# A change to a kernel

A Trainium2 kernel in raw Bass. Each change is traced through the code before it is run; then its result is given, and at the end why.

## The inputs

From the reference program:

~~~python
D_MODEL = 1024
BATCH = 1
SEQ = 128
DEPTH = 2
DEC_BATCH = 1
DEC_SEQ = 256
PAST_LEN = 128
GRID_W = 64
D_CONV = 512
CONV_WIDTH = 31
N_HEADS_B = 4
HEAD_DIM_B = 64
D_ATTN = N_HEADS_B * 2 * HEAD_DIM_B
D_IN_EVEN = 2 * D_CONV + 3 * D_ATTN
D_MIX_OUT = D_CONV + D_ATTN
N_FOURIER_GROUPS = 4
N_EXPERT_GROUPS = 4
EXPERTS_PER_GROUP = 4
N_EXPERTS = N_EXPERT_GROUPS * EXPERTS_PER_GROUP
TOP_K_IN_GROUP = 2
D_EXPERT = 512
ROPE_BASE = 10000.0
Q_BLOCK = 128
N_ATTN_LAYERS = (DEPTH + 1) // 2
N_FOURIER_LAYERS = DEPTH // 2
EPS = 1e-6
kernel_name = 'hybrid_diffusion_conv_diffattn_fnet_hmoe_step'
~~~

The reference program's inputs, by name, type and shape:

~~~text
x_prompt: float32 [1, 128, 1024]
x_sample: float32 [1, 256, 1024]
cache_k: float32 [1, 1, 128, 4, 128]
cache_v: float32 [1, 1, 128, 4, 128]
c: float32 [1, 1024]
c_ctx: float32 [1024]
w_mod: float32 [2, 1024, 6144]
b_mod: float32 [2, 6144]
norm1_g: float32 [2, 1024]
norm2_g: float32 [2, 1024]
w_in_even: float32 [1, 1024, 2560]
conv_w: float32 [1, 31, 512]
conv_b: float32 [1, 512]
conv_ln_g: float32 [1, 512]
conv_ln_b: float32 [1, 512]
lambda_q1: float32 [1, 64]
lambda_k1: float32 [1, 64]
lambda_q2: float32 [1, 64]
lambda_k2: float32 [1, 64]
subln_g: float32 [1, 128]
w_out_even: float32 [1, 1024, 1024]
w_fnet: float32 [1, 1024, 1024]
w_router_group: float32 [2, 1024, 4]
b_router_group: float32 [2, 4]
w_router_expert: float32 [2, 1024, 16]
b_router_expert: float32 [2, 16]
w_gate_exp: float32 [2, 16, 1024, 512]
w_up_exp: float32 [2, 16, 1024, 512]
w_down_exp: float32 [2, 16, 512, 1024]
final_norm_g: float32 [1024]
~~~

## The kernel

This version passes the check below. Parts that the changes do not touch are left out, as marked.

~~~python
import numpy as np
import concourse.bass as bass
from concourse import mybir
from contextlib import ExitStack
D = 1024
TOK = 384
TB = 3
NE = 16
SLOTS = 2 * TOK
F = 512
UNIT = 2048
RAW, SPL = 6, 3
SPLM = 4
PAD = 15
TAPS = 31
ZS = 2 * PAD + 128
ZL = ZS + 256 + PAD
CL = ZL - 2 * PAD
EPS = 1e-6
BIG = 100000.0
WIN, WOUT, MOE0, WF, MOE1, END = 0, 10, 14, 110, 114, 210
# ... lines 22 to 32 left out
C_ID, C_TRI, C_ONE = 0, 128, 256
C_COS, C_SIN = 384, 448
C_J4, C_J16 = 512, 516
C_EP = 548
C_P = 599
# ... lines 38 to 44 stand in the diff
    c[:, C_ID:C_ID + 128] = np.eye(128)
    c[:, C_TRI:C_TRI + 128] = p[:, None] < p[None, :]
# ... lines 47 to 78 left out
def build(nc, x_prompt, x_sample, cache_k, cache_v, c, c_ctx, w_mod, b_mod, norm1_g, norm2_g, w_in_even,
# ... lines 80 to 87 left out
    with ctx:
        def sem(name):
            return ctx.enter_context(nc.semaphore(name))
        at = [16512]
        def place(name, words, dt=f32, shape=None, over=None):
            off = over if over is not None else at[0]
            if over is None:
                at[0] += -(-4 * words // 32) * 32
            return nc.alloc_sbuf_tensor_at(name, [128] + list(shape or [words]), dt, offset=off)
# ... lines 97 to 103 left out
        hTh = place("hTh", 3 * D, f32r, [8, TOK])
        hTl = place("hTl", 3 * D, f32r, [8, TOK])
        kT = place("kT", 2048, f32, [4, 512], over=o_th)
        pA = place("pA", 768, f32, [2, 384], over=o_th + 8192)
        qT = place("qT", 1536, f32, [4, TOK], over=o_tl)
        wT = place("wT", 768, f32, [2, 384], over=o_tl + 6144)
        pB = place("pB", 768, f32, [2, 384], over=o_tl + 9216)
        o_par = at[0]
        par = place("par", 6 * D, f32, [3, 2, D])
# ... lines 113 to 118 stand in the diff
        o_s = at[0]
        vt = place("vt", 1536, f32, [3, 512])
        zpad = place("zpad", 4 * ZL, f32, [4, ZL])
        conv = place("conv", 4 * CL, f32, [4, CL])
        sig = place("sig", 768, f32, [2, TOK])
        end_s = at[0]
        rtmp = place("rtmp", 2048, f32, [4, 512], over=o_par)
# ... lines 126 to 142 left out
        cst = place("cst", C_N)
# ... lines 144 to 146 left out
        cwr = place("cwr", 512)
        mrow2 = place("mrow2", 512, f32, [2, 256], over=o_cwr)
        cw = place("cw", 128, f32, [4, 32])
        lnb = place("lnb", 1024, f32, [2, 512])
        o_lamv = at[0]
# ... lines 152 to 158 stand in the diff
        wrh = place("wrh", 160, f32r, [8, 20])
        wrl = place("wrl", 160, f32r, [8, 20])
        brt = place("brt", 40, f32, [2, 20])
        small = place("small", 160)
# ... lines 163 to 168 left out
        ps = ctx.enter_context(nc.psum_tensor("ps", [128, 8, 512], f32))
        ident = cst[:, C_ID:C_ID + 128]
# ... lines 171 to 175 left out
        ysl = nc.dram_tensor("ysl", [SLOTS, D], f32).ap()
        s_raw = [sem(f"raw_loaded{i}") for i in range(RAW)]
        s_hi, s_lo, s_unit = sem("unit_rounded"), sem("unit_split"), sem("unit_used")
        s_cst, s_small, s_yin, s_cT = sem("consts_in"), sem("small_in"), sem("y_in"), sem("cond_in")
# ... lines 180 to 186 stand in the diff
        s_tp, s_th, s_tl = sem("transposed"), sem("t_hi"), sem("t_lo")
        s_sig, s_z, s_qkv = sem("sigmoid"), sem("glu"), sem("qkv_out")
        s_zp, s_rope = sem("pads_zero"), sem("rope")
        s_cwt, s_cw = sem("taps_transposed"), sem("taps_ready")
        s_cach, s_kv = sem("cache_in"), sem("kv_stored")
# ... lines 192 to 198 stand in the diff
        s_wrin, s_wrh, s_wrl, s_lg = sem("router_in"), sem("router_hi"), sem("router_lo"), sem("logits")
        s_lgT, s_lgc = sem("logits_T"), sem("logits_T_copied")
        s_mx = sem("largest_count")
        s_rg, s_re, s_sel, s_cum, s_route = sem("gate_in"), sem("gate_exp"), sem("selected"), sem("counted"), sem("routed")
        s_xsc, s_xtp, s_xth, s_xtl = sem("x_scattered"), sem("x_transposed"), sem("x_hi"), sem("x_lo")
        s_xg = [sem(f"x_gathered{i}") for i in range(2)]
        s_sg, s_hid, s_htp, s_hth, s_htl = sem("silu_gate"), sem("hidden"), sem("hid_transposed"), sem("hid_hi"), sem("hid_lo")
        s_yev, s_ysc = sem("y_evac"), sem("y_scattered")
# ... lines 207 to 224 left out
        def _(sp):
# ... lines 226 to 236 left out
            def overflow_loads(l):
# ... lines 238 to 240 left out
                with sp.If(cnt > 128):
                    sp.wait_ge(s_unit, (MOE0, MOE1)[l] + 6 * NE)
                    for b in (1, 2):
                        with sp.Fori(0, NE) as e:
                            for u in range(6):
                                n0 = 6 * NE * (b - 1)
                                if u == 0:
                                    sp.wait_ge(O["i"], e + (17 * (b - 1) + 1))
                                if u >= 2:
                                    sp.wait_ge(O["u"], e * 6 + (n0 + u - 1))
                                sp.dma_start(wov[:, u % 2, :], expert_src(l, e, u)).then_inc(O["w"][u % 2], 16)
            def mod_loads(q0, q1):
                for q in range(q0, q1):
                    m, c, kp = q // 12, q % 12 // 4, q % 4
                    c0 = 3 * D * (m % 2) + D * c
# ... lines 256 to 262 stand in the diff
                load(ring(WIN + j), win[:, :, 256 * col:256 * col + 256], k=8)
            mod_loads(12, 32)
# ... lines 265 to 268 left out
            for l, base in enumerate((MOE0, MOE1)):
# ... lines 270 to 286 left out
                if l == 0:
                    mod_loads(46, 48)
# ... lines 289 to 294 stand in the diff
        def overflow_pool(pool, l):
            O = OV[l]
            pool.wait_ge(s_mx, l + 1)
            cnt = pool.value_load(mxi[0:1, 0:1], min_val=0, max_val=TOK)
            with pool.If(cnt > 128):
                for b in (1, 2):
                    with pool.Fori(0, NE) as e:
                        n0 = NE * (b - 1)
# ... lines 303 to 313 left out
        def _(pool):
            n = [0]
            def link(ins):
                n[0] += 1
                ins.then_inc(s_pch, 1)
                pool.wait_ge(s_pch, n[0])
            def root(out, in_, tmp, scale, w, done):
                link(nc.gpsimd.tensor_scalar(tmp, in_, scale, EPS, ALU.mult, ALU.add))
# ... lines 322 to 335 stand in the diff
            pool.dma_start(lnb[:, 1, :], conv_ln_b[0].partition_broadcast(128)).then_inc(s_yin, 16)
            pool.dma_start(sub[:], subln_g[0].partition_broadcast(128)).then_inc(s_yin, 16)
            for l in range(2):
                pool.dma_start(brt[:, l, 0:4], b_router_group[l].partition_broadcast(128)).then_inc(s_yin, 16)
                pool.dma_start(brt[:, l, 4:20], b_router_expert[l].partition_broadcast(128)).then_inc(s_yin, 16)
            nc.gpsimd.memset(zpad[:], 0.0).then_inc(s_zp, 1)
# ... lines 342 to 346 left out
            def finish(m):
# ... lines 348 to 350 left out
                gain = (norm1_g, norm2_g)[s][l].rearrange("(x n) -> x n", n=128)
                bias = b_mod[l, 3 * D * s:3 * D * (s + 1)].rearrange("(x n) -> x n", n=128)
# ... lines 353 to 364 left out
            for l in range(2):
                pool.wait_ge(s_cst, 16)
                pool.wait_ge(s_sq, 6 * l + 3)
                root(small[:, 3:6], small[:, 0:3], small[:, 6:9], 1.0 / D, 3, s_rstd)
                if l == 0:
# ... lines 370 to 399 stand in the diff
                    root(small[:, 57:60], small[:, 48:54].rearrange("p (t s) -> p s t", s=2)[:, 1, :], small[:, 60:63], 1.0, 3, s_rsz)
                finish(2 * l + 1)
                pool.wait_ge(s_mdone, 32 * l + 16)
                if l == 0:
                    pool.wait_ge(s_tp, 6)
                else:
                    pool.wait_ge(s_h, 9)
# ... lines 407 to 466 left out
        def _(pe):
            def mm(out, a, b, start, stop):
                return nc.tensor.matmul(out, a, b, start=start, stop=stop)
# ... lines 470 to 475 left out
            def unit(g, k):
                return (H[:, g % SPL, :].rearrange("p (k n) -> p k n", k=k),
                        L[:, g % SPL, :].rearrange("p (k n) -> p k n", k=k))
# ... lines 479 to 484 stand in the diff
                for k in range(2):
                    for j in range(4):
# ... lines 487 to 502 stand in the diff
            def project(g0, n0):
                for j in range(4):
                    wait_unit(g0 + j)
                    if j >= 2:
                        pe.wait_ge(s_yo, n0 + j - 1)
                    wh, wl = unit(g0 + j, 8)
                    for t in range(TB):
                        for k in range(8):
                            c0 = slice(128 * t, 128 * t + 128)
# ... lines 512 to 539 stand in the diff
                    def qkv_unit(j, b):
                        wait_unit(WIN + j)
                        wh, wl = unit(WIN + j, 8)
                        for t in range(TB):
                            for k in range(8):
                                c0 = slice(128 * t, 128 * t + 128)
# ... lines 546 to 577 stand in the diff
                    def scores(u):
                        t, hd = divmod(u, 4)
# ... lines 580 to 605 left out
                    for u in range(12):
                        if u + 1 < 12:
                            scores(u + 1)
                        for q in range(12 + 20 * u // 12, 12 + 20 * (u + 1) // 12):
# ... lines 610 to 615 stand in the diff
                        for cc in range(4):
                            last = nc.tensor.transpose(ps[:, t, 128 * cc:128 * cc + 128], conv[:, cc, c0:c0 + 128], ident)
                        last.then_inc(s_ztp, 1)
                    def cat_ready(t):
                        if t == 0:
                            pe.wait_ge(s_zn, 3)
                            pe.wait_ge(s_on, 1)
# ... lines 623 to 629 stand in the diff
                    pe.wait_ge(s_pev, 9)
# ... lines 631 to 660 left out
                if l == 0:
# ... lines 662 to 668 stand in the diff
                    last = mm3(ps[0:20, 6, 0:TOK], wrh[:, k, :], wrl[:, k, :], hTh[:, k, :], hTl[:, k, :], False, k == 7)
                last.then_inc(s_lgT, 1)
                pe.wait_ge(s_lgc, l + 1)
                for t in range(TB):
# ... lines 673 to 677 left out
                tri, one = cst[:, C_TRI:C_TRI + 128], cst[:, C_ONE:C_ONE + 128]
# ... lines 679 to 756 left out
                with pe.If(cnt > 128):
                    for b in (1, 2):
                        with pe.Fori(0, NE) as e:
                            n0 = NE * (b - 1)
# ... lines 761 to 790 left out
        def overflow_act(act, l):
# ... lines 792 to 794 left out
            with act.If(cnt > 128):
                for b in (1, 2):
                    with act.Fori(0, NE) as e:
                        n0 = NE * (b - 1)
# ... lines 799 to 811 left out
        def _(act):
            def split(g, i=None):
                n = 16 * (ring(g) // RAW + 1)
                act.wait_ge(s_raw[ring(g) % RAW], n if i is None else i * 16 + n)
                if WF <= g < WF + SPL:
                    act.wait_ge(s_unit, WF)
                elif g >= SPL:
                    act.wait_ge(s_unit, g - SPL + 1 if i is None else i * 6 + (g - SPL + 1))
                nc.scalar.activation(H[:, g % SPL, :], raw[:, ring(g) % RAW, :], ACT.Copy).then_inc(s_hi, 1)
            def squares(added=None):
                for t in range(TB):
                    if added is not None:
                        act.wait_ge(s_gu, added + t + 1)
                    nc.scalar.activation(h[:, t, :], y[:, t, :], ACT.Square, accum_out=small[:, t:t + 1]).then_inc(s_sq, 1)
            def t_hi(r):
                for t in range(TB):
                    act.wait_ge(s_tp, 3 * r + t + 1)
                    for b in range(2):
                        nc.scalar.activation(hTh[:, 4 * b:4 * b + 4, 128 * t:128 * t + 128],
                                             ps[:, 2 * t + b, :].rearrange("p (k n) -> p k n", k=4), ACT.Copy).then_inc(s_th, 1)
            def f_hi(q):
                act.wait_ge(s_s2, q + 1)
                for oc in range(2):
                    nc.scalar.activation(hTh[:, 2 * q + oc, :], ps[:, 4 + 2 * (q % 2) + oc, 0:TOK], ACT.Copy).then_inc(s_fh, 1)
# ... lines 836 to 851 stand in the diff
                    act.wait_ge(s_mxs[ci % 2], 32 * (ci // 2))
                nc.scalar.activation(mrow2[:, ci % 2, :], ps[:, bank, 0:256], ACT.Copy).then_inc(s_pev, 1)
                act.wait_ge(s_pev, ci + 1)
                for cond in range(2):
                    act.dma_start(modx[ci // 3, cond, D * (ci % 3):D * (ci % 3) + D].rearrange("(j n) -> j n", j=4),
                                  quads(mrow2[:, ci % 2, :], cond)).then_inc(s_mxs[ci % 2], 16)
            def count(n, i, by):
                return n if i is None else i * (2 * by) + n
            def split_unit(l, n, i=None):
# ... lines 861 to 863 left out
                if n < SPLM:
                    act.wait_ge(s_unit, base if l == 0 or n == SPL else base - 2 + n)
                    if n == SPL:
                        act.wait_ge(s_h, 6 * l + 6)
                else:
                    act.wait_ge(s_unit, count(base + n - SPLM + 1, i, 6))
# ... lines 870 to 881 stand in the diff
                            act.wait_ge(s_z, 2)
                        nc.scalar.activation(sig[:], ps[:, b:b + 2, 0:TOK], ACT.Sigmoid).then_inc(s_sig, 1)
# ... lines 884 to 899 stand in the diff
                        act.wait_ge(s_atp, j + 1)
                        nc.scalar.activation(dst, ps[:, j, :].rearrange("p (k n) -> p k n", k=4), ACT.Copy).then_inc(s_aT, 1)
                    def exps(u):
# ... lines 903 to 906 left out
                        for cc in range(2):
                            nc.scalar.activation((pA, pB)[u % 2][:, cc, 0:nk], ps[:, 2 * (u % 2) + cc, 0:nk], ACT.Exp,
                                                 bias=small[:, 64 + 2 * u + cc:65 + 2 * u + cc], scale=0.125,
                                                 accum_out=small[:, 88 + 2 * u + cc:89 + 2 * u + cc]).then_inc(s_p, 1)
                    exps(0)
                    for u in range(12):
                        t, hd = divmod(u, 4)
# ... lines 914 to 919 stand in the diff
                        act.wait_ge(s_wtp, u + 1)
                        if u >= 2:
                            act.wait_ge(s_pv, u - 1)
                        nc.scalar.activation(wT[:, u % 2, 0:n], ps[:, 4 + u % 2, 0:n], ACT.Copy).then_inc(s_wT, 1)
# ... lines 924 to 1111 left out
        def _(dve):
            n = [0]
            def link(ins):
                n[0] += 1
                ins.then_inc(s_dch, 1)
                dve.wait_ge(s_dch, n[0])
            def rest(g, i=None):
                dve.wait_ge(s_hi, g + 1 if i is None else i * 6 + (g + 1))
                nc.vector.tensor_tensor(L[:, g % SPL, :], raw[:, ring(g) % RAW, :], H[:, g % SPL, :].bitcast(f32),
                                        ALU.subtract).then_inc(s_lo, 1)
            def count(n, i, by):
                return n if i is None else i * (2 * by) + n
            def rest_unit(l, n, i=None):
                base = (MOE0, MOE1)[l]
                dve.wait_ge(s_hi, count(base + n + 1, i, 6))
                a, b = hi_lo(n, 1)
                nc.vector.tensor_tensor(b[:, 0, :], raw[:, ring(base + n) % RAW, :], a[:, 0, :].bitcast(f32),
# ... lines 1129 to 1135 stand in the diff
                                            hTh[hs].bitcast(f32), ALU.subtract).then_inc(s_tl, 1)
            def mod():
                dve.wait_ge(s_bmod, 128)
                dve.wait_ge(s_plain, 4)
                nc.vector.tensor_tensor(mrt[:, 0, :], ps[:, 6, 0:256], bz[:, 0, :], ALU.add).then_inc(s_mrow, 1)
                dve.wait_ge(s_plain, 8)
# ... lines 1142 to 1157 stand in the diff
                for t in range(TB):
                    cond = min(t, 1)
                    link(nc.vector.scalar_tensor_tensor(out=h[:, t, :], in0=y[:, t, :], scalar=small[:, 3 + t:4 + t],
                                                        in1=par[:, 1, cond, :], op0=ALU.mult, op1=ALU.mult))
                    nc.vector.tensor_tensor(h[:, t, :], h[:, t, :], par[:, 0, cond, :], ALU.add).then_inc(s_h, 1)
            def project(g0):
                dve.wait_ge(s_gate, 16 if g0 == WOUT else 48)
                for j in range(4):
                    dve.wait_ge(s_unit, g0 + j + 1)
                    c0 = slice(256 * j, 256 * j + 256)
                    for t in range(TB):
                        ins = nc.vector.tensor_tensor(tmp3[:, t, :], ps[:, 4 * (j % 2) + t, 0:256], par[:, 2, min(t, 1), c0], ALU.mult)
# ... lines 1170 to 1179 left out
                    if j == 0:
                        rest(g0 + SPL)
                    elif g0 == WF:
                        rest_unit(1, j - 1)
# ... lines 1184 to 1218 stand in the diff
                                                    ALU.mult).then_inc(s_z, 1)
# ... lines 1220 to 1237 stand in the diff
                        b = 2 * (u % 2)
                        link(nc.vector.tensor_reduce(out=small[:, 112 + 2 * u:114 + 2 * u], in_=ps[:, b:b + 2, 0:nk], axis=AX.X,
                                                     op=ALU.max, negate=True))
                        nc.vector.tensor_scalar(small[:, 64 + 2 * u:66 + 2 * u], small[:, 112 + 2 * u:114 + 2 * u], 0.125, None,
                                                ALU.mult).then_inc(s_nm, 1)
                    neg_max(0)
                    for u in range(12):
# ... lines 1245 to 1249 left out
                        rs = small[:, 136 + 2 * u:138 + 2 * u]
                        link(nc.vector.reciprocal(rs, small[:, 88 + 2 * u:90 + 2 * u]))
                        link(nc.vector.tensor_scalar(rs[:, 1:2], rs[:, 1:2], lams[:, 5:6], None, ALU.mult))
# ... lines 1253 to 1260 stand in the diff
                        link(nc.vector.bn_stats(rt[:, 6 * t:6 * t + 6], ps[:, t, :]))
                        nc.vector.bn_aggr(small[:, 48 + 2 * t:50 + 2 * t], rt[:, 6 * t:6 * t + 6]).then_inc(s_zv, 1)
                    link(nc.vector.tensor_scalar(sub[:], sub[:], 1.0 - LAM_INIT, None, ALU.mult))
# ... lines 1264 to 1362 left out
                for t in range(TB):
# ... lines 1364 to 1369 left out
                    nc.vector.tensor_tensor(y[:, t, :], y[:, t, :], gb[:], ALU.add).then_inc(s_gu, 1)
                dve.wait_ge(s_gu, 3 * l + 3)
                nc.vector.memset(rt[:, 719:720], 0.0).then_inc(s_y, 1)
            dve.wait_ge(s_par, 112)
            for t in range(TB):
# ... lines 1375 to 1381 stand in the diff
        "w_out_even", "w_fnet", "w_router_group", "b_router_group", "w_router_expert", "b_router_expert",
        "w_gate_exp", "w_up_exp", "w_down_exp", "final_norm_g"]
# ... lines 1384 to 1401 left out
~~~

## The check

Each version is built for the chip and then run in the instruction-level simulator with its race detector on. The run must end, and the outputs must be finite and agree with the reference within bounds. A version can fail by a data race, a semaphore race, a deadlock, NaN or inf, wrong values, a read of memory that it has not written, or a refusal by the build. The simulator fills memory that was never written with NaN and refuses most reads of bytes that still belong to an earlier tile.

## Change 1, to the kernel above

~~~diff
--- before.py
+++ after.py
@@ -38,7 +38,7 @@
 C_HALF = 602
 C_SC = 618
 C_N = 619
-W_IN_ORDER = (2, 0, 4, 5, 6, 7, 3, 1, 8, 9)
+W_IN_ORDER = (2, 0, 3, 1, 4, 5, 6, 7, 8, 9)
 def constants():
     c = np.zeros((128, C_N), np.float32)
     p = np.arange(128)
@@ -113,6 +113,8 @@
         mrt = place("mrt", 768, f32, [3, 256], over=o_par + 16 * D)
         bz = place("bz", 1024, f32, [4, 256], over=o_par + 20 * D)
         cat = place("cat", 3 * D, f32, [3, D], over=o_par)
+        hf = place("hf", 3 * D, f32, [8, TOK], over=o_par)
+        prod = place("prod", 2 * CL, f32, [2, CL], over=o_par + 8 * D)
         ck = place("ck", 512, over=o_par + 12 * D)
         cv = place("cv", 512, over=o_par + 12 * D + 2048)
         wov = place("wov", 2 * UNIT, f32, [2, UNIT], over=o_par)
@@ -152,7 +154,9 @@
         lamv = place("lamv", 256, f32, [4, 64])
         mbias = place("mbias", 128, over=o_lamv)
         mgain = place("mgain", 128, over=o_lamv + 512)
+        o_mset = at[0]
         mset = place("mset", 128)
+        mcol = place("mcol", 32, f32, [2, 8, 2], over=o_mset)
         lams = place("lams", 8)
         sub = place("sub", 128)
         wr = place("wr", 160, f32, [8, 20])
@@ -180,7 +184,8 @@
         s_bmod, s_zb = sem("bias_in"), sem("bias_zero")
         s_sil, s_cz = sem("cond_silu"), sem("cond_zero")
         s_mrow, s_mst, s_par = sem("mod_row"), sem("gate_stored"), sem("par_in")
-        s_bc = sem("mod_broadcast")
+        s_yx, s_mtp, s_mcol = sem("x_in"), sem("mod_transposed"), sem("mod_columns")
+        s_hf, s_mh, s_ml = sem("first_h"), sem("first_hi"), sem("first_lo")
         s_gate, s_plain, s_pev = sem("gates_in"), sem("plain_used"), sem("plain_evac")
         s_mxs, s_mset, s_mdone = [sem(f"products_stored{i}") for i in range(2)], sem("set_in"), sem("set_done")
         s_sq, s_rstd, s_h = sem("sq_sum"), sem("rstd"), sem("h_ready")
@@ -192,7 +197,7 @@
         s_atp, s_aT, s_sc, s_nm, s_p = sem("qk_transposed"), sem("qk_T"), sem("scores"), sem("neg_max"), sem("probs")
         s_w, s_wtp, s_wT, s_pv, s_o = sem("weights"), sem("w_transposed"), sem("w_T"), sem("pv"), sem("o_out")
         s_lam, s_le, s_rso, s_on = sem("lam_dots"), sem("lam_exp"), sem("o_rstd"), sem("o_normed")
-        s_tap = sem("taps_added")
+        s_tap, s_prod, s_ptap = sem("taps_added"), sem("tap_products"), sem("tap_products_added")
         s_conv, s_ztp, s_zv, s_rsz, s_zn, s_zs = (sem("conv_done"), sem("z_transposed"), sem("z_var"), sem("z_rstd"),
                                                  sem("z_normed"), sem("z_silu"))
         s_yo, s_y = sem("proj_added"), sem("y_ready")
@@ -256,7 +261,7 @@
                     src = w_mod[m // 2].rearrange("(p k) n -> p k n", p=128)[:, 2 * kp:2 * kp + 2, c0:c0 + D]
                     load(plain_ring(q), src, k=2)
             mod_loads(0, 8)
-            win = w_in_even[0].rearrange("(p k) n -> p k n", p=128)
+            win = w_in_even[0].rearrange("(k p) n -> p k n", p=128)
             for j, col in enumerate(W_IN_ORDER):
                 if j == 6:
                     mod_loads(8, 12)
@@ -289,6 +294,9 @@
                     wfn = w_fnet[0].rearrange("(k p) n -> p k n", p=128)
                     for j in range(4):
                         load(ring(WF + j), wfn[:, :, 256 * j:256 * j + 256], k=8)
+        def first_columns(k, cond):
+            b = k // 4
+            return ps[:, b + 2:b + 5:2, 128 * (k % 4):128 * (k % 4) + 128] if cond else ps[:, b:b + 1, 128 * (k % 4):128 * (k % 4) + 128]
         def hold(pool, signal, value):
             pool.wait_ge(signal, value)
             pool.sem_inc(s_hold, 1)
@@ -322,14 +330,12 @@
                 nc.gpsimd.tensor_tensor(out, tmp, cst[:, C_HALF:C_HALF + w], ALU.pow).then_inc(done, 1)
             nc.gpsimd.memset(bz[:], 0.0).then_inc(s_zb, 1)
             pool.wait_ge(s_zb, 1)
+            pool.dma_start(cwr[0:31, :], conv_w[0]).then_inc(s_small, 16)
+            pool.dma_start(cwr[31:32, :], conv_b[0:1, :]).then_inc(s_small, 16)
             for i in range(2):
                 for c in range(3):
                     pool.dma_start(quads(bz[:, c, :], i), b_mod[0, D * c:D * c + D].rearrange("(j n) -> j n", j=4)).then_inc(s_bmod, 16)
                 pool.dma_start(quads(bz[:, 3, :], i), norm1_g[0].rearrange("(j n) -> j n", j=4)).then_inc(s_bmod, 16)
-            pool.dma_start(cwr[0:31, :], conv_w[0]).then_inc(s_small, 16)
-            pool.dma_start(cwr[31:32, :], conv_b[0:1, :]).then_inc(s_small, 16)
-            pool.dma_start(y[:, 0, :], x_prompt[0]).then_inc(s_yin, 16)
-            pool.dma_start(y[:, 1:3, :], x_sample[0].rearrange("(t p) n -> p t n", p=128)).then_inc(s_yin, 16)
             for i, v in enumerate((lambda_q1, lambda_k1, lambda_q2, lambda_k2)):
                 pool.dma_start(lamv[:, i, :], v[0].partition_broadcast(128)).then_inc(s_yin, 16)
             pool.dma_start(lnb[:, 0, :], conv_ln_g[0].partition_broadcast(128)).then_inc(s_yin, 16)
@@ -370,30 +376,43 @@
                     pool.wait_ge(s_h, 3)
                     pool.dma_start(ck[:], cache_k[0, 0].rearrange("s h e -> s (h e)")).then_inc(s_cach, 16)
                     pool.dma_start(cv[:], cache_v[0, 0].rearrange("s h e -> s (h e)")).then_inc(s_cach, 16)
+                    def taps(t0, t1):
+                        for tap in range(t0, t1):
+                            pool.wait_ge(s_prod, tap + 1)
+                            if tap > 1:
+                                pool.wait_ge(s_ptap, tap - 1)
+                            nc.gpsimd.tensor_tensor(conv[:, 0, :], conv[:, 0, :], prod[:, tap % 2, :], ALU.add).then_inc(s_ptap, 1)
+                    def rope(i):
+                        for t in (1, 2):
+                            x = h[:, t, 512 * i:512 * i + 512].rearrange("p (g a w f) -> p g a w f", g=8, a=2, w=2)
+                            x1, x2 = x[:, :, :, 0, :], x[:, :, :, 1, :]
+                            def tab(o):
+                                v = cst[:, o + 32 * (t - 1):o + 32 * t].rearrange("p (a f) -> p a f", a=2)
+                                return v.unsqueeze(1).to_broadcast([128, 8, 2, 16])
+                            r = [rtmp[:, j, 256 * (t - 1):256 * t].rearrange("p (g a f) -> p g a f", g=8, a=2) for j in range(4)]
+                            nc.gpsimd.tensor_tensor(r[0], x1, tab(C_COS), ALU.mult)
+                            nc.gpsimd.tensor_tensor(r[1], x2, tab(C_SIN), ALU.mult)
+                            nc.gpsimd.tensor_tensor(r[2], x1, tab(C_SIN), ALU.mult)
+                            link(nc.gpsimd.tensor_tensor(r[3], x2, tab(C_COS), ALU.mult))
+                            nc.gpsimd.tensor_tensor(x1, r[0], r[1], ALU.subtract)
+                            nc.gpsimd.tensor_tensor(x2, r[2], r[3], ALU.add).then_inc(s_rope, 1)
+                        pool.wait_ge(s_rope, 2 * i + 2)
+                    taps(1, 16)
+                    pool.wait_ge(s_qkv, 2)
+                    rope(0)
+                    taps(16, 18)
+                    pool.wait_ge(s_qkv, 4)
+                    rope(1)
+                    pool.wait_ge(s_qkv, 6)
+                    pool.dma_start(new_k[0, 0].rearrange("s h e -> s (h e)"), h[:, 0, 512:1024]).then_inc(s_kv, 16)
+                    pool.dma_start(new_v[0, 0].rearrange("s h e -> s (h e)"), vt[:, 0, :]).then_inc(s_kv, 16)
+                    taps(18, TAPS)
                     pool.wait_ge(s_mrow, 3)
                     for cond in range(2):
                         pool.dma_start(modd[0, cond, 2, :].rearrange("(j n) -> j n", j=4),
                                        quads(mrt[:, 2, :], cond)).then_inc(s_mst, 16)
                     pool.wait_ge(s_mst, 32)
                     load_gate(0)
-                    pool.wait_ge(s_qkv, 4)
-                    for t in (1, 2):
-                        x = h[:, t, :].rearrange("p (g a w f) -> p g a w f", g=16, a=2, w=2)
-                        x1, x2 = x[:, :, :, 0, :], x[:, :, :, 1, :]
-                        def tab(o):
-                            v = cst[:, o + 32 * (t - 1):o + 32 * t].rearrange("p (a f) -> p a f", a=2)
-                            return v.unsqueeze(1).to_broadcast([128, 16, 2, 16])
-                        r = [rtmp[:, i, :].rearrange("p (g a f) -> p g a f", g=16, a=2) for i in range(4)]
-                        nc.gpsimd.tensor_tensor(r[0], x1, tab(C_COS), ALU.mult)
-                        nc.gpsimd.tensor_tensor(r[1], x2, tab(C_SIN), ALU.mult)
-                        nc.gpsimd.tensor_tensor(r[2], x1, tab(C_SIN), ALU.mult)
-                        link(nc.gpsimd.tensor_tensor(r[3], x2, tab(C_COS), ALU.mult))
-                        nc.gpsimd.tensor_tensor(x1, r[0], r[1], ALU.subtract)
-                        nc.gpsimd.tensor_tensor(x2, r[2], r[3], ALU.add).then_inc(s_rope, 1)
-                        pool.wait_ge(s_rope, t)
-                    pool.wait_ge(s_qkv, 6)
-                    pool.dma_start(new_k[0, 0].rearrange("s h e -> s (h e)"), h[:, 0, 512:1024]).then_inc(s_kv, 16)
-                    pool.dma_start(new_v[0, 0].rearrange("s h e -> s (h e)"), vt[:, 0, :]).then_inc(s_kv, 16)
                     pool.wait_ge(s_o, 12)
                     root(small[:, 24:36], small[:, 12:24], small[:, 36:48], 1.0 / 128, 12, s_rso)
                     pool.wait_ge(s_zv, 3)
@@ -479,6 +498,8 @@
             def plain(q, bank):
                 r, kp = plain_ring(q), q % 4
                 pe.wait_ge(s_raw[r % RAW], 16 * (r // RAW + 1))
+                if q == 16:
+                    pe.wait_ge(s_mrow, 3)
                 if kp == 0 and q >= 20:
                     pe.wait_ge(s_pev, q // 4 - 4)
                 w = raw[:, r % RAW, :].rearrange("p (k n) -> p k n", k=2)
@@ -487,16 +508,10 @@
                         last = mm(ps[32 * j:32 * j + 32, bank, 0:256], cS[:, 2 * kp + k, :], w[:, k, 256 * j:256 * j + 256],
                                   kp + k == 0, kp + k == 4)
                 last.then_inc(s_plain, 1)
-            def broadcast(c, cond):
-                for j in range(4):
-                    one = ident[:, 32 * j + cond:32 * j + cond + 1].to_broadcast([128, 128])
-                    b = 4 * cond + 2 * (1 - c) + j // 2
-                    last = mm(ps[:, b, 256 * (j % 2):256 * (j % 2) + 256], one, mrt[:, c, :], True, True)
-                last.then_inc(s_bc, 1)
             def transposes(src, r, ready):
                 for t in range(TB):
                     ready(t)
-                    v = src[:, t, :].rearrange("p (c k) -> p k c", k=8)
+                    v = src[:, t, :].rearrange("p (c k) -> p k c" if r else "p (k c) -> p k c", k=8)
                     for k in range(8):
                         last = nc.tensor.transpose(ps[:, 2 * t + k // 4, 128 * (k % 4):128 * (k % 4) + 128], v[:, k, :], ident)
                     last.then_inc(s_tp, 1)
@@ -512,28 +527,34 @@
                             last = mm3(ps[:, 4 * (j % 2) + t, 0:256], hTh[:, k, c0], hTl[:, k, c0], wh[:, k, :], wl[:, k, :],
                                        k == 0, k == 7)
                     last.then_inc(s_unit, 1)
+            pe.wait_ge(s_sil, 1)
+            for q in range(4):
+                plain(q, 6)
             pe.wait_ge(s_cst, 16)
             pe.wait_ge(s_small, 32)
             for i in range(4):
                 last = nc.tensor.transpose(ps[:, 5, 32 * i:32 * i + 32], cwr[0:32, 128 * i:128 * i + 128], cst[0:32, 0:32])
             last.then_inc(s_cwt, 1)
-            pe.wait_ge(s_sil, 1)
-            for q in range(8):
-                plain(q, 6 + q // 4)
+            for q in range(4, 7):
+                plain(q, 7)
             pe.wait_ge(s_cw, 1)
-            pe.wait_ge(s_mrow, 2)
-            for cond in range(2):
-                for c in (1, 0):
-                    broadcast(c, cond)
+            transposes(h, 0, lambda t: pe.wait_ge(s_h, t + 1))
+            plain(7, 7)
+            for c in range(2):
+                pe.wait_ge(s_mrow, c + 1)
+                for b in range(2):
+                    last = nc.tensor.transpose(ps[:, 6 + c, 128 * b:128 * b + 128], mrt[:, c, 128 * b:128 * b + 128], ident)
+                last.then_inc(s_mtp, 1)
+            pe.wait_ge(s_mcol, 2)
             for l in range(2):
                 if l == 0:
-                    transposes(h, 0, lambda t: pe.wait_ge(s_h, t + 1))
-                    pe.wait_ge(s_tl, 6)
                     def glu_unit(j, b):
                         wait_unit(WIN + j)
                         wh, wl = unit(WIN + j, 8)
                         for cc in range(2):
                             for k in range(8):
+                                if j == 0 and cc == 0:
+                                    pe.wait_ge(s_ml, k + 1)
                                 c0 = slice(128 * cc, 128 * cc + 128)
                                 last = mm3(ps[:, b + cc, 0:TOK], wh[:, k, c0], wl[:, k, c0], hTh[:, k, :], hTl[:, k, :], k == 0, k == 7)
                         last.then_inc(s_unit, 1)
@@ -546,32 +567,27 @@
                                 last = mm3(ps[:, b + t, 0:256], hTh[:, k, c0], hTl[:, k, c0], wh[:, k, :], wl[:, k, :],
                                            k == 0, k == 7)
                         last.then_inc(s_unit, 1)
-                    glu_unit(0, 0)
-                    glu_unit(1, 2)
-                    qkv_unit(2, 4)
+                    glu_unit(0, 6)
+                    glu_unit(1, 0)
+                    glu_unit(2, 2)
+                    glu_unit(3, 4)
                     pe.wait_ge(s_z, 2)
-                    qkv_unit(3, 0)
-                    pe.wait_ge(s_qkv, 1)
-                    qkv_unit(4, 4)
-                    pe.wait_ge(s_qkv, 2)
-                    qkv_unit(5, 0)
+                    pe.wait_ge(s_sig, 2)
+                    qkv_unit(4, 0)
+                    pe.wait_ge(s_z, 4)
+                    qkv_unit(5, 4)
                     for q in range(8, 12):
                         plain(q, 7)
-                    pe.wait_ge(s_qkv, 3)
-                    glu_unit(6, 4)
-                    pe.wait_ge(s_qkv, 4)
-                    glu_unit(7, 2)
-                    pe.wait_ge(s_sig, 2)
-                    qkv_unit(8, 4)
-                    pe.wait_ge(s_z, 4)
-                    qkv_unit(9, 0)
+                    for i in range(4):
+                        pe.wait_ge(s_qkv, i + 1)
+                        qkv_unit(6 + i, 4 * (i % 2))
                     pe.wait_ge(s_qkv, 6)
                     pe.wait_ge(s_cach, 32)
                     srcs = [h[:, 0, 512:1024], h[:, 0, 0:512], ck[:, :], h[:, 1, 512:1024], h[:, 2, 512:1024],
                             h[:, 1, 0:512], h[:, 2, 0:512]]
                     for j, src in enumerate(srcs):
                         if j == 3:
-                            pe.wait_ge(s_rope, 2)
+                            pe.wait_ge(s_rope, 4)
                         for hd in range(4):
                             last = nc.tensor.transpose(ps[:, j, 128 * hd:128 * hd + 128], src[:, 128 * hd:128 * hd + 128], ident)
                         last.then_inc(s_atp, 1)
@@ -610,6 +626,7 @@
                             plain(q, 6 + (q // 4 - 3) % 2)
                         values(u)
                     pe.wait_ge(s_p, 24)
+                    pe.wait_ge(s_ptap, TAPS - 1)
                     pe.wait_ge(s_conv, 1)
                     for t in range(TB):
                         c0 = 0 if t == 0 else ZS - PAD + 128 * (t - 1)
@@ -623,7 +640,7 @@
                             pe.wait_ge(s_o, 12)
                         pe.wait_ge(s_zs, t + 1)
                     transposes(cat, 1, cat_ready)
-                    pe.wait_ge(s_tl, 12)
+                    pe.wait_ge(s_tl, 6)
                     project(WOUT, 0)
                 else:
                     pe.wait_ge(s_h, 9)
@@ -662,7 +679,7 @@
                     for q in range(32, 36):
                         plain(q, 7)
                 transposes(h, 2 + l, lambda t: (pe.wait_ge(s_h, 6 * l + 4 + t), pe.wait_ge(s_yo, 4 * l + 4)))
-                pe.wait_ge(s_tl, 18 + 6 * l)
+                pe.wait_ge(s_tl, 12 + 6 * l)
                 pe.wait_ge(s_wrl, l + 1)
                 for k in range(8):
                     mm(ps[0:20, 6, 0:TOK], wrl[:, k, :], hTl[:, k, :], k == 0, False)
@@ -836,16 +853,18 @@
             act.dma_start(cT[:, 0, :], c_ctx.rearrange("(p k) -> p k", p=128)).then_inc(s_cT, 16)
             act.dma_start(cT[:, 1, :], c[0].rearrange("(p k) -> p k", p=128)).then_inc(s_cT, 16)
             act.dma_start(cst[:], consts).then_inc(s_cst, 16)
+            act.dma_start(y[:, 0, :], x_prompt[0]).then_inc(s_yx, 16)
+            act.dma_start(y[:, 1:3, :], x_sample[0].rearrange("(t p) n -> p t n", p=128)).then_inc(s_yx, 16)
             def router_in(l):
                 act.dma_start(wr[:, :, 0:4], w_router_group[l].rearrange("(p k) n -> p k n", p=128)).then_inc(s_wrin, 16)
                 act.dma_start(wr[:, :, 4:20], w_router_expert[l].rearrange("(p k) n -> p k n", p=128)).then_inc(s_wrin, 16)
             act.wait_ge(s_cT, 32)
             act.wait_ge(s_cz, 1)
             nc.scalar.activation(cS[:, :, 0:2].rearrange("p k c -> p c k"), cT[:], ACT.Silu).then_inc(s_sil, 1)
+            act.wait_ge(s_yx, 32)
+            squares()
             act.wait_ge(s_cwt, 1)
             nc.scalar.activation(cw[:].rearrange("p a b -> p (a b)"), ps[:, 5, 0:128], ACT.Copy).then_inc(s_cw, 1)
-            for g in range(SPL):
-                split(g)
             def rows(ci, bank):
                 act.wait_ge(s_plain, 4 * ci + 16)
                 if ci >= 2:
@@ -870,12 +889,17 @@
                 nc.scalar.activation(hi_lo(n, 1)[0][:, 0, :], raw[:, r % RAW, :], ACT.Copy).then_inc(s_hi, 1)
             for l in range(2):
                 if l == 0:
-                    act.wait_ge(s_yin, 16 * 13)
-                    squares()
-                    act.wait_ge(s_lam, 1)
-                    nc.scalar.activation(lams[:, 2:4], lams[:, 0:2], ACT.Exp).then_inc(s_le, 1)
+                    split(WIN)
+                    act.wait_ge(s_tp, 3)
+                    act.wait_ge(s_mcol, 2)
+                    for k in range(8):
+                        for cond in range(2):
+                            nc.scalar.activation(hTh[:, k, 128 * cond:128 + 256 * cond].rearrange("p (t n) -> p t n", n=128),
+                                                 first_columns(k, cond), ACT.Identity, bias=mcol[:, 0, k, cond:cond + 1],
+                                                 scale=mcol[:, 1, k, cond:cond + 1]).then_inc(s_mh, 1)
+                    split(WIN + 1)
+                    split(WIN + 2)
                     router_in(0)
-                    t_hi(0)
                     def sigmoid_out(j, b):
                         act.wait_ge(s_unit, WIN + j + 1)
                         if j:
@@ -884,16 +908,40 @@
                     def qkv_out(j, b, dst):
                         act.wait_ge(s_unit, WIN + j + 1)
                         nc.scalar.activation(dst, ps[:, b:b + 3, 0:256], ACT.Copy).then_inc(s_qkv, 1)
-                    sigmoid_out(0, 0)
+                    def products(t0, t1):
+                        for tap in range(t0, t1):
+                            src = zpad[:, 0, tap:tap + CL]
+                            if tap:
+                                if tap > 2:
+                                    act.wait_ge(s_ptap, tap - 2)
+                                ins = nc.scalar.activation(prod[:, tap % 2, :], src, ACT.Copy, scale=cw[:, 0, tap:tap + 1])
+                            else:
+                                act.wait_ge(s_cw, 1)
+                                act.wait_ge(s_z, 2)
+                                ins = nc.scalar.activation(conv[:, 0, :], src, ACT.Identity, bias=cw[:, 0, 31:32], scale=cw[:, 0, 0:1])
+                            ins.then_inc(s_prod, 1)
+                    sigmoid_out(0, 6)
                     split(WIN + 3)
                     split(WIN + 4)
-                    for i in range(4):
-                        qkv_out(2 + i, 4 * (1 - i % 2), h[:, :, 256 * i:256 * i + 256])
-                        split(WIN + 5 + i)
-                    sigmoid_out(6, 4)
+                    products(0, 4)
+                    sigmoid_out(2, 2)
+                    split(WIN + 5)
+                    products(4, 8)
+                    split(WIN + 6)
+                    products(8, 12)
+                    qkv_out(4, 0, h[:, :, 0:256])
+                    split(WIN + 7)
+                    products(12, 16)
+                    qkv_out(5, 4, h[:, :, 256:512])
+                    split(WIN + 8)
+                    products(16, 18)
+                    qkv_out(6, 0, h[:, :, 512:768])
                     split(WIN + 9)
-                    qkv_out(8, 4, vt[:, :, 0:256])
-                    qkv_out(9, 0, vt[:, :, 256:512])
+                    qkv_out(7, 4, h[:, :, 768:1024])
+                    qkv_out(8, 0, vt[:, :, 0:256])
+                    qkv_out(9, 4, vt[:, :, 256:512])
+                    act.wait_ge(s_lam, 1)
+                    nc.scalar.activation(lams[:, 2:4], lams[:, 0:2], ACT.Exp).then_inc(s_le, 1)
                     dsts = [kT[:, :, 0:128], qT[:, :, 0:128], kT[:, :, 128:256], kT[:, :, 256:384], kT[:, :, 384:512],
                             qT[:, :, 128:256], qT[:, :, 256:384]]
                     for j, dst in enumerate(dsts):
@@ -914,6 +962,9 @@
                         n = 128 if t == 0 else 384
                         if u + 1 < 12:
                             exps(u + 1)
+                        products(18 + (TAPS - 18) * u // 8, 18 + (TAPS - 18) * (u + 1) // 8 if u < 8 else 0)
+                        if u == 8:
+                            act.wait_ge(s_ptap, TAPS - 1)
                         for q in range(12 + 20 * u // 12, 12 + 20 * (u + 1) // 12):
                             if q % 4 == 3:
                                 rows(q // 4 - 3, 6 + (q // 4 - 3) % 2)
@@ -1129,7 +1180,7 @@
                                         ALU.subtract).then_inc(s_lo, 1)
             def t_lo(r):
                 for j in range(6):
-                    dve.wait_ge(s_th, 6 * r + j + 1)
+                    dve.wait_ge(s_th, 6 * (r - 1) + j + 1)
                     t, b = divmod(j, 2)
                     hs = (slice(None), slice(4 * b, 4 * b + 4), slice(128 * t, 128 * t + 128))
                     nc.vector.tensor_tensor(hTl[hs], ps[:, j, :].rearrange("p (k n) -> p k n", k=4),
@@ -1142,16 +1193,20 @@
                 link(nc.vector.tensor_tensor(mrt[:, 1, :], ps[:, 7, 0:256], bz[:, 1, :], ALU.add))
                 nc.vector.scalar_tensor_tensor(out=mrt[:, 1, :], in0=mrt[:, 1, :], scalar=1.0, in1=bz[:, 3, :],
                                                op0=ALU.add, op1=ALU.mult).then_inc(s_mrow, 1)
-            def norm_first():
-                dve.wait_ge(s_rstd, 1)
-                for t in range(TB):
-                    c = min(t, 1)
-                    gain, shift = (ps[:, 4 * c + i:4 * c + i + 2, :].rearrange("p b n -> p (b n)") for i in (0, 2))
-                    dve.wait_ge(s_bc, 2 * c + 1)
-                    link(nc.vector.scalar_tensor_tensor(out=h[:, t, :], in0=y[:, t, :], scalar=small[:, 3 + t:4 + t],
-                                                        in1=gain, op0=ALU.mult, op1=ALU.mult))
-                    dve.wait_ge(s_bc, 2 * c + 2)
-                    nc.vector.tensor_tensor(h[:, t, :], h[:, t, :], shift, ALU.add).then_inc(s_h, 1)
+                for c in range(2):
+                    dve.wait_ge(s_mtp, c + 1)
+                    nc.vector.tensor_copy(
+                        mcol[:, c, :, :].rearrange("p (j b) r -> p j b r", b=2),
+                        ps[:, 6 + c, 0:256].rearrange("p (b j r) -> p j b r", b=2, j=4)[:, :, :, 0:2]).then_inc(s_mcol, 1)
+            def first_h(k):
+                for cond in range(2):
+                    nc.vector.tensor_scalar(hf[:, k, 128 * cond:128 + 256 * cond].rearrange("p (t n) -> p t n", n=128),
+                                            first_columns(k, cond), mcol[:, 1, k, cond:cond + 1], mcol[:, 0, k, cond:cond + 1],
+                                            ALU.mult, ALU.add).then_inc(s_hf, 1)
+            def first_lo(k):
+                dve.wait_ge(s_hf, 2 * k + 2)
+                dve.wait_ge(s_mh, 2 * k + 2)
+                nc.vector.tensor_tensor(hTl[:, k, :], hf[:, k, :], hTh[:, k, :].bitcast(f32), ALU.subtract).then_inc(s_ml, 1)
             def norm(j):
                 dve.wait_ge(s_rstd, j + 1)
                 dve.wait_ge(s_par, 32 * j)
@@ -1184,35 +1239,47 @@
             nc.vector.memset(cS[:], 0.0).then_inc(s_cz, 1)
             for l in range(2):
                 if l == 0:
-                    dve.wait_ge(s_yin, 16 * 13)
+                    dve.wait_ge(s_yx, 32)
+                    dve.wait_ge(s_rstd, 1)
+                    for t in range(TB):
+                        nc.vector.tensor_scalar(h[:, t, :], y[:, t, :], small[:, 3 + t:4 + t], None, ALU.mult).then_inc(s_h, 1)
+                    mod()
+                    dve.wait_ge(s_mcol, 2)
+                    dve.wait_ge(s_tp, 3)
+                    first_h(0)
+                    for k in range(8):
+                        if k < 7:
+                            first_h(k + 1)
+                        first_lo(k)
+                        if k == 2:
+                            rest(WIN)
+                    rest(WIN + 1)
+                    rest(WIN + 2)
+                    dve.wait_ge(s_yin, 16 * 11)
                     for i in range(2):
                         last = nc.vector.scalar_tensor_tensor(out=rt[:, 64 * i:64 * i + 64], in0=lamv[:, 2 * i, :], scalar=1.0,
                                                               in1=lamv[:, 2 * i + 1, :], op0=ALU.mult, op1=ALU.mult,
                                                               accum_out=lams[:, i:i + 1])
                     last.then_inc(s_lam, 1)
-                    dve.wait_ge(s_le, 1)
-                    link(nc.vector.tensor_tensor(lams[:, 4:5], lams[:, 3:4], lams[:, 2:3], ALU.subtract))
-                    link(nc.vector.tensor_scalar(lams[:, 5:6], lams[:, 4:5], -0.2, None, ALU.add))
-                    mod()
-                    norm_first()
-                    for g in range(SPL):
-                        rest(g)
-                    t_lo(0)
+                    steps = [(1, tap) for tap in range(ALONE)]
+                    for i in range(TAPS):
+                        steps += [(1, ALONE + i)] if ALONE + i < TAPS else []
+                        steps += [(2, i), (3, i)]
+                    at_step = {step: i for i, step in enumerate(steps)}
                     def taps(n0, n1):
-                        for step in range(n0, n1):
-                            pair, tap, cc = step // (2 * TAPS), step % (2 * TAPS) // 2, 2 * (step // (2 * TAPS)) + step % 2
+                        for cc, tap in steps[n0:n1]:
                             src = zpad[:, cc, tap:tap + CL]
                             if tap:
-                                dve.wait_ge(s_tap, step - 1)
+                                dve.wait_ge(s_tap, at_step[cc, tap - 1] + 1)
                                 ins = nc.vector.scalar_tensor_tensor(out=conv[:, cc, :], in0=src, scalar=cw[:, cc, tap:tap + 1],
                                                                      in1=conv[:, cc, :], op0=ALU.mult, op1=ALU.add)
                             else:
-                                dve.wait_ge(s_z, 2 * pair + 2)
+                                dve.wait_ge(s_z, 2 * (cc // 2) + 2)
                                 ins = nc.vector.tensor_scalar(conv[:, cc, :], src, cw[:, cc, 0:1], cw[:, cc, 31:32],
                                                               ALU.mult, ALU.add)
                             ins.then_inc(s_tap, 1)
                     def glu(i, b):
-                        dve.wait_ge(s_unit, WIN + (2, 8)[i])
+                        dve.wait_ge(s_unit, WIN + 2 * i + 2)
                         dve.wait_ge(s_sig, i + 1)
                         for t0, t1, o in ((0, 128, PAD), (128, 384, ZS)):
                             nc.vector.tensor_tensor(zpad[:, 2 * i:2 * i + 2, o:o + t1 - t0], ps[:, b:b + 2, t0:t1], sig[:, :, t0:t1],
@@ -1220,18 +1287,22 @@
                     dve.wait_ge(s_zp, 1)
                     dve.wait_ge(s_cw, 1)
                     rest(WIN + 3)
-                    glu(0, 2)
+                    glu(0, 0)
+                    taps(0, 2)
                     rest(WIN + 4)
+                    taps(2, 9)
+                    rest(WIN + 5)
+                    taps(9, ALONE)
+                    glu(1, 4)
                     for i in range(4):
-                        taps(8 * i, 8 * i + 8)
-                        rest(WIN + 5 + i)
+                        rest(WIN + 6 + i)
+                        taps(ALONE + 7 * i, ALONE + 7 * i + 7)
                     dve.wait_ge(s_plain, 12)
                     nc.vector.tensor_tensor(mrt[:, 2, :], ps[:, 7, 0:256], bz[:, 2, :], ALU.add).then_inc(s_mrow, 1)
-                    taps(32, 40)
-                    rest(WIN + 9)
-                    taps(40, 48)
-                    glu(1, 2)
-                    taps(48, FIRST)
+                    taps(ALONE + 28, FIRST)
+                    dve.wait_ge(s_le, 1)
+                    link(nc.vector.tensor_tensor(lams[:, 4:5], lams[:, 3:4], lams[:, 2:3], ALU.subtract))
+                    link(nc.vector.tensor_scalar(lams[:, 5:6], lams[:, 4:5], -0.2, None, ALU.add))
                     def neg_max(u):
                         nk = 128 if u < 4 else 384
                         dve.wait_ge(s_sc, u + 1)
@@ -1253,8 +1324,8 @@
                         link(nc.vector.tensor_scalar(p[:, 0, 0:nk], p[:, 0, 0:nk], rs[:, 0:1], None, ALU.mult))
                         nc.vector.scalar_tensor_tensor(out=p[:, 0, 0:nk], in0=p[:, 1, 0:nk], scalar=rs[:, 1:2],
                                                        in1=p[:, 0, 0:nk], op0=ALU.mult, op1=ALU.add).then_inc(s_w, 1)
-                        taps(FIRST + (4 * TAPS - FIRST) * u // 12, FIRST + (4 * TAPS - FIRST) * (u + 1) // 12)
-                    dve.wait_ge(s_tap, 4 * TAPS)
+                        taps(FIRST + (3 * TAPS - FIRST) * u // 12, FIRST + (3 * TAPS - FIRST) * (u + 1) // 12)
+                    dve.wait_ge(s_tap, 3 * TAPS)
                     nc.vector.memset(rt[:, 718:719], 0.0).then_inc(s_conv, 1)
                     for t in range(TB):
                         dve.wait_ge(s_ztp, t + 1)
@@ -1375,7 +1446,7 @@
                 dve.wait_ge(s_rstd, 4 + t + 1)
                 nc.vector.scalar_tensor_tensor(out=h[:, t, :], in0=y[:, t, :], scalar=small[:, 3 + t:4 + t],
                                                in1=par[:, 0, 0, :], op0=ALU.mult, op1=ALU.mult).then_inc(s_h, 1)
-FIRST = 70
+ALONE, FIRST = 14, 58
 LAM_INIT = 0.8 - 0.6
 _INS = ["x_prompt", "x_sample", "cache_k", "cache_v", "c", "c_ctx", "w_mod", "b_mod", "norm1_g", "norm2_g", "w_in_even",
         "conv_w", "conv_b", "conv_ln_g", "conv_ln_b", "lambda_q1", "lambda_k1", "lambda_q2", "lambda_k2", "subln_g",
~~~

### Trace

1. Hunks in order.
- `W_IN_ORDER`: glu units 0 to 3, then q, k, v as 4 to 9.
- New `hf` and `prod` over `o_par`, `mcol` over `mset`.
- `s_bc` removed; `s_yx, s_mtp, s_mcol, s_hf, s_mh, s_ml, s_prod, s_ptap` added.
- `win` becomes `(k p) n`; `first_columns` added.
- Pool: y loads leave `s_yin`; tap adds added, rope halved per call.
- PE: broadcasts give way to transposes of `mrt`; `plain(16)` gets a wait; projection banks reordered; `s_tl` targets drop by 6.
- ACT: y loads, early squares, affine writes of `hTh`, tap products.
- DVE: `first_h`, `first_lo`, `mcol` copy, channel blocks 1 to 3 only, `ALONE, FIRST = 14, 58`.

2. Bytes from `o_par`: `hf` 0..12288; `prod` starts at 8192, CL = 429-30 = 399, so it ends at 11384; `rtmp` 0..8192; `ck` 12288; `cv` 14336..16384; `mrt` 16384..19456; `bz` 20480..24576. `hf` ends where `ck` begins. Does `prod` overwrite live `hf`? The first product write follows `act.wait_ge(s_z, 2)`; `glu(0, 0)` needs `s_unit` 2, and PE unit 0 waited `s_ml` 8, after the last `hf` read. `rtmp` follows `s_qkv` 2, later still. Both close.

3. `cat` block t=2 occupies 8192..12288, over `prod`. ACT waits `s_ptap` 30 at u=8, the first unit with t=2. The line storing unit outputs is left out; the printed wait covers ACT and what follows from it. The gate load overwrites `mrt` and `bz` after `s_mrow` 3, itself after DVE saw `s_mtp` 2, so PE's reads are over.

4. Layout. For r=0, column k*128+c goes to chunk k, partition c, matching `(k p)` in `win`. A `mrt` row 32j+cond, column 128b+p, is channel 256j+128b+p. Its transpose sits at `ps[p, 6+c, 128b+32j+cond]`; the view `p j b r` goes to `mcol` k=2j+b, giving channel 128k+p. Shapes are [128,4,2,2] on both sides. Index 0 is shift and 1 gain, as the Identity bias and scale use them. Are unused rows NaN? `cS` and `bz` are zeroed and matmuls cover 32 rows per quarter, so they are finite.

5. `first_columns`: cond 0 gives bank b, [128,1,128]; cond 1 gives banks b+2 and b+4, [128,2,128]. Chunk 0 uses banks 0,2,4; chunk 7 uses 1,3,5. Outputs 0:128 and 128:384 match.

6. Both ACT and DVE read these banks after `s_tp` 3 and `s_mcol` 2, with nothing between ACT's read of chunk k and `first_h(k)`. Is this a conflict? No byte is written, so it is not a read/write race. The Trainium skill's PSUM page does say that ScalarE and VectorE reading one bank and quadrant together raise `PSUM_COLLISION` on the chip. The check is a simulator with a race detector; whether it counts two reads is not printed. This stays open as a risk.

7. PSUM writers. Bank 5 taps are copied before `s_cw`, then h transposes use 0..5. `mrt` transposes enter bank 6 after `s_mrow` 1 and bank 7 after 2. Unit 0 uses 6,7 after `s_mcol` 2. Units 1, 2, 3 use 0-1, 2-3, 4-5, after `s_ml` 8, which implies `s_hf` 16 and `s_mh` 16. Unit 4 uses 0..2 after `s_z` 2 and `s_sig` 2. Unit 5 uses 4..6 after `s_z` 4, bank 6 freed by the first sigmoid. Units 6 to 9 alternate after `s_qkv` 1..4, matching the evacuations. Bank 7: DVE reads plain 11's result before `s_mrow` 3, and `plain(16)` waits for it. Closed.

8. Counts. `s_yin`: 4+2+1+4 = 11 DMAs, waited at 176. `s_yx`: 2, waited at 32. `s_bmod`: 8, 128. `s_h`: still 3. `s_rope`: 4, PE waits 4. `s_th` loses its first 6, and `t_lo` uses `6 * (r - 1)`; `s_tl` targets become 6, 12, 18 for r = 1, 2, 3. Each agrees.

9. Taps. Product tap t writes slot t%2 after `s_ptap` t-2: tap 3 waits 1, tap 17 waits 15, tap 30 waits 28. Pool's tap t waits `s_prod` t+1 and `s_ptap` t-1. Calls cover 0..17, then u=0 gives 18, u=7 reaches 31; for u≥8 the conditional end is 0, an empty range. DVE steps: 14 + 17 + 62 = 93 = 3*31, and each tap waits its own predecessor. Channel blocks 2 and 3 start after `glu(1, 4)`. PE waits `s_ptap` 30 and `s_conv` before reading `conv`.

10. Cycle hunt. PE transposes need `s_h` 3, which DVE gives before `mod()`, fed by `s_rstd` from squares that precede `s_cwt` on ACT. PE reaches `s_cwt` after plains 0..3, which need only `s_sil`. Unit 0 needs `rest(WIN)`, issued at k=2 after ACT's first split. Split 3 needs `s_unit` 1, split 6 `s_unit` 4, split 9 `s_unit` 7. For split 9, unit 6 (the seventh) needs `s_qkv` 1 and `rest(6)`; both precede. Product 17 needs Pool's tap 15, in `taps(1, 16)` before the `s_qkv` 2 wait. Product 18 needs tap 16, issued after `rope(0)`, whose `s_qkv` 2 ACT gave earlier. `s_lam` precedes the DVE wait on `s_le`. No cycle shows.

11. Rope: 8 groups × 2 × 2 × 16 = 512 columns; each temporary is 256 words, split by t. `rope(0)` touches q columns after `s_qkv` 2, `rope(1)` k columns after 4; `s_rope` 2 ends the first use of `rtmp` before the second. `mcol` lies in `mset`, whose refill code is left out; the printed `finish(1)` comes much later on Pool.

12. Forecast: ordering, counts and layouts close. The riskiest new access is the parallel ACT and DVE reading of banks 0..5; it writes nothing, and later PE writes there are held by `pe.wait_ge(s_ml, k + 1)`. A pass is likeliest, with a bank conflict as the main alternative.

Verdict before the run: it passes the check (chance of passing: 70 in 100).

### Result

The version failed with a data race.

~~~text
PsumBankConflict: PSUM bank conflict (core 0): DVE READ(ps) and the earlier Activation READ(ps) both use PSUM bank 0, partitions 0-31, and nothing orders them: the earlier instruction is Activation instruction #18 and engine DVE is only synchronized with Activation instructions through #10.
Prior Instruction I-5201 : ACT Activation out=[dt.float32r@hTh_54_set+1152:[[3072, 128], [1, 128]]] in=[dt.float32@ps_set+384:[[4096, 128], [1, 128]], dt.float32@mcol_103_set+6:[[32, 128], [1, 1]], dt.float32@mcol_103_set+22:[[32, 128], [1, 1]], 0] func=ActivationFunctionType.Identity  update:S[first_hi]++1
Current Instruction I-6262 : DVE TensorScalarPtr wait:S[transposed]>=3 out=[dt.float32@hf_65_set:[[3072, 128], [1, 128]]] in=[dt.float32@ps_set:[[4096, 128], [1, 128]], dt.float32@mcol_103_set+16:[[32, 128], [1, 1]], dt.float32@mcol_103_set:[[32, 128], [1, 1]]] op0=AluOpType.mult reverse0=False op1=AluOpType.add reverse1=False apply_transpose=False is_tensor_scalar_addr=False is_scalar_tensor_tensor=False is_tensor_tensor_scan=False negate_second_output=False  update:S[first_h]++1
~~~

## Trying a fix

Step 6 found this pair but left it open. ACT instruction #18 reads bank 0 at element 384 (chunk 3) while `first_h(0)` reads element 0; ordering reaches only #10. One engine must read these banks: DVE already stores `hf`, so ACT can round that copy from SBUF.

~~~diff
--- before.py
+++ after.py
@@ -891,11 +891,7 @@
                 if l == 0:
                     split(WIN)
-                    act.wait_ge(s_tp, 3)
-                    act.wait_ge(s_mcol, 2)
                     for k in range(8):
-                        for cond in range(2):
-                            nc.scalar.activation(hTh[:, k, 128 * cond:128 + 256 * cond].rearrange("p (t n) -> p t n", n=128),
-                                                 first_columns(k, cond), ACT.Identity, bias=mcol[:, 0, k, cond:cond + 1],
-                                                 scale=mcol[:, 1, k, cond:cond + 1]).then_inc(s_mh, 1)
+                        act.wait_ge(s_hf, 2 * k + 2)
+                        nc.scalar.activation(hTh[:, k, :], hf[:, k, :], ACT.Copy).then_inc(s_mh, 1)
                     split(WIN + 1)
                     split(WIN + 2)
@@ -1206,5 +1202,5 @@
             def first_lo(k):
                 dve.wait_ge(s_hf, 2 * k + 2)
-                dve.wait_ge(s_mh, 2 * k + 2)
+                dve.wait_ge(s_mh, k + 1)
                 nc.vector.tensor_tensor(hTl[:, k, :], hf[:, k, :], hTh[:, k, :].bitcast(f32), ALU.subtract).then_inc(s_ml, 1)
             def norm(j):
~~~

Only DVE now reads banks 0 to 5 for the first norm, and PE's later writes there still follow `s_ml` 8. `s_mh` now gives eight increments, matched by `k + 1`. `first_h(k)` never waits for ACT's chunk k, so no cycle arises, and `prod` overwrites `hf` only after `s_z` 2. `hTl` stays the exact remainder of `hf`. The main risk is a second fault in the tap, rope or left-out code that this stop hid. Chance of passing: 80 in 100.

The patched version passed the check.

The run confirms the patch within the check; the patched version was not run on a chip. It cures the conflict, since ACT no longer reads these banks for the first norm. "One engine must read these banks" is too strong: a DVE wait for all of ACT's reads, placed before `first_h(0)`, would order them too. Given up are ACT's own affine and its overlap with DVE on the same chunk.

## Why change 1 failed

The PSUM page of the Trainium skill decides it: ScalarE and VectorE may not be in one bank and quadrant at once, even to read. Before the change `t_lo` waited on `s_th` before each bank that ACT had read, and `norm_first` read the broadcast banks on DVE alone. On a chip, not run, the page gives `PSUM_COLLISION`, status 1004 and mostly wrong data for readers that overlap.

The trace in hindsight. Step 6 reached the exact place and then misjudged it. It said "No byte is written, so it is not a read/write race" and that "whether it counts two reads is not printed". The first is true but does not clear the pair. The check as printed does not name a PSUM bank conflict, but the rule that the same step cited was reason to count the unordered pair as a fault rather than an open risk.

Step 12 leaned on the same point with "it writes nothing", said that ordering closes, which is false for this pair, and forecast a pass.

The wait of `t_lo` on `s_th`, which the change drops for the first norm, showed an order that keeps to the rule. The new `first_h` holds no wait of its own, and `first_h(0)` and `first_h(1)` run before DVE's first wait on `s_mh`. The waits in `first_lo` then count chunks, while ACT's later chunks read the same bank.

Step 10 has a smaller slip: plains 0..3 do not "need only `s_sil`", since `plain` also waits on `s_raw` for its load. The failure did not come from it.

On recount these points of steps 2, 7, 8 and 9 hold: `prod` ends at 11384, `s_yin` is waited at 176, the DVE taps make 93 steps, and the later PE writes to banks 0 to 5 are held by `s_ml` 8.

To carry over. When two of TensorE, ScalarE and VectorE access PSUM, list bank and quadrant for each pair of accesses from different engines. Where a pair shares both, require an order between the two, direct or through another engine, even when both only read.
